# A change to a kernel

A Trainium2 kernel in raw Bass. Each change is traced through the code before it is run; then its result is given, and at the end why.

## The inputs

From the reference program:

~~~python
D_MODEL = 1024
BATCH = 1
SEQ = 1024
DEPTH = 1
CHUNK = 64
NORM_EPS = 1e-6
HG_HEADS = 4
HG_DK = 128
HG_DV = 128
HG_KEY = HG_HEADS * HG_DK
HG_VAL = HG_HEADS * HG_DV
GLA_HEADS = 4
GLA_DK = 64
GLA_DV = 128
GLA_KEY = GLA_HEADS * GLA_DK
GLA_VAL = GLA_HEADS * GLA_DV
GLA_RANK = 16
GLA_TAU = 16.0
ML_HEADS = 4
ML_DK = 64
ML_DV = 128
ML_KEY = ML_HEADS * ML_DK
ML_VAL = ML_HEADS * ML_DV
CONV_K = 4
D_MIX = HG_VAL + GLA_VAL + ML_VAL
SEGMENTS = (
    ("hg_q", HG_KEY), ("hg_f", HG_KEY), ("hg_i", HG_VAL), ("hg_z", HG_VAL),
    ("gla_q", GLA_KEY), ("gla_k", GLA_KEY), ("gla_v", GLA_VAL), ("gla_a", GLA_RANK), ("gla_z", GLA_VAL),
    ("ml_q", ML_KEY), ("ml_k", ML_KEY), ("ml_v", ML_VAL), ("ml_i", ML_HEADS), ("ml_f", ML_HEADS),
    ("ml_o", ML_VAL), ("ml_z", ML_VAL),
)
N_IN = (3 * HG_KEY + HG_VAL) - HG_KEY + HG_VAL + (2 * GLA_KEY + 2 * GLA_VAL + GLA_RANK) + (2 * ML_KEY + 3 * ML_VAL + 2 * ML_HEADS)
_first_inputs = first_inputs
RET_HEADS = 4
def setup_inputs(seed=0):
    out = dict(first_inputs(seed))
    for name, value in second_inputs(seed + 1).items():
        if name != "x":
            out[name + "_2"] = value
    for name, value in third_inputs(seed + 2).items():
        if name != "x":
            out[name + "_3"] = value
    return out
def setup_inputs(seed=0):
    import zlib
    import numpy as np
    out = dict(_drawn_inputs(seed))
    spreads = {}
    factors = {}
    for name, (base, spread) in spreads.items():
        noise = np.random.default_rng([zlib.crc32(name.encode()), seed]).standard_normal(out[name].shape)
        drawn = base * np.exp(spread * noise) if base else spread * noise
        out[name] = jnp.asarray(drawn.astype(out[name].dtype))
    for name, factor in factors.items():
        out[name] = (out[name] * factor).astype(out[name].dtype)
    return out
~~~

## The kernel

This version passes the check below. Parts that the changes do not touch are left out, as marked.

~~~python
from contextlib import ExitStack
import numpy as np
import concourse.bass as bass
from concourse import mybir
from concourse.alu_op_type import AluOpType as ALU
ACT = mybir.ActivationFunctionType
F32 = mybir.dt.float32
U32 = mybir.dt.uint32
P = 128
T = 1024
D = 1024
KD = D // P
C = 128
NCH = T // C
NORM_EPS = 1e-6
LN_EPS = 1e-5
# ... lines 17 to 23 left out
class Chain:
    def __init__(self, eng, sem, base=0):
        self.eng, self.sem, self.base, self.k = eng, sem, base, 0
    def __call__(self, ins):
        self.k += 1
        ins.then_inc(self.sem, 1)
        self.eng.wait_ge(self.sem, self.base + self.k)
    def ends(self, per):
        assert self.k == per, (self.k, per)
# ... lines 33 to 39 left out
def chunks(ap, n=NCH):
    return ap.rearrange("p (c t) -> p c t", c=n)
class Stage:
# ... lines 43 to 54 left out
    def sb(self, name, shape, dt=F32):
        return self.ctx.enter_context(self.nc.sbuf_tensor(f"{self.name}_{name}", shape, dt))
    def sem(self, name):
        self.sems.append(self.nc.alloc_semaphore(f"{self.name}_{name}"))
        return self.sems[-1]
    def block(self):
        block = self.ctx.enter_context(self.nc.Block())
        @block.gpsimd
        def _(pool):
            for s in Stage.ended:
                pool.sem_clear(s)
        return block
class Core:
    pass
def pair(core, n):
    return core.ps[:, n * T:(n + 1) * T]
def project_half(pe, out, w, h, half, m=P, c0=0, nk=KD):
    t = slice(half * 512, half * 512 + 512)
    for k in range(nk):
        ins = pe.matmul(out[0:m, t], w[:, k * P + c0:k * P + c0 + m], h[:, k, t], start=(k == 0), stop=(k == nk - 1))
    return ins
def project_features(pe, out, w, h, m=P, c0=0, nk=KD):
    for half in range(2):
        ins = project_half(pe, out, w, h, half, m, c0, nk)
    return ins
# ... lines 80 to 82 left out
        ins = pe.matmul(o, h[:, k, c * C:c * C + C], w[:, k * P:k * P + P],
                        start=(k == 0), stop=(k == nk - 1 and bias is None))
    if bias is not None:
        ins = pe.matmul(o, ones[0:1, :], bias, start=False, stop=True)
# ... lines 87 to 89 left out
        ins = project_chunk(pe, out, w, h, c, ones, bias, nk)
# ... lines 91 to 100 left out
class Filler:
    def __init__(self, core, st, name, pair_n, wt, first, park, park_first, kinds, ring=2):
        self.core, self.wt, self.first, self.park, self.park_first = core, wt, first, park, park_first
# ... lines 104 to 108 left out
        self.done, self.kept = st.sem(name + "_done"), st.sem(name + "_kept")
    def load(self, sp, u, head=False):
        for i in range(self.n):
            at = (self.first + i) * P if head else sp.snap(u * (self.n * P) + (self.first + i) * P)
            if not head or i >= self.ring:
                sp.wait_ge(self.done, u * self.n + (i + 1 - self.ring))
            src = self.wt[at:at + P, :] if head else self.wt[bass.ds(at, P), :]
            sp.dma_start(self.w[:, i % self.ring, :], src).then_inc(self.loaded[i % self.ring], 16)
    def multiply(self, pe, u, i, part=0, parts=1):
        s, (layout, _, bias) = i % self.ring, self.kinds[i]
# ... lines 119 to 127 left out
        else:
            row = self.core.brow[0:1, bass.ds(u * P + bias, P)]
            for c in range(part * NCH // parts, (part + 1) * NCH // parts):
# ... lines 131 to 136 stand in the diff
        if i >= self.ring:
            act.wait_ge(self.stored[s], u * (16 * self.n // self.ring) + 16 * (i // self.ring))
        kw = {"bias": self.core.col_at(bias, u)} if layout == "features" and bias else {}
# ... lines 140 to 142 left out
        act.dma_start(self.park[bass.ds(at, P), :], self.kept_sb[:, s, :]).then_inc(self.stored[s], 16)
    def begin(self, act):
        act.sem_inc(self.kept, 1)
    def end(self, act, u):
        for s in range(self.ring):
            act.wait_ge(self.stored[s], u * (16 * self.n // self.ring) + 16 * (self.n // self.ring))
def load_input(core, x_dram):
    nc = core.nc
    with Stage(nc, "ldx") as st:
# ... lines 152 to 154 left out
        block = st.block()
        @block.sync
        def _(sp):
            for c in range(NCH):
                if c >= 2:
                    sp.wait_ge(turned, c - 1)
                sp.dma_start(xin[:, c % 2, :], x_dram[c * P:(c + 1) * P, :]).then_inc(loaded[c % 2], 16)
# ... lines 162 to 172 left out
        def _(dve):
# ... lines 174 to 185 stand in the diff
                if k >= 2:
                    act.wait_ge(summed, k - 1)
                act.activation(sq[:, k % 2, :], src[:, k, :], ACT.Square).then_inc(squared, 1)
            act.wait_ge(summed, KD)
            act.activation(rstd[:, :], pair(core, 0), ACT.Sqrt, bias=core.const(eps)).then_inc(rooted, 1)
        @block.tensor
        def _(pe):
            for k in range(KD):
                pe.wait_ge(squared, k + 1)
                for half in range(2):
                    ins = pe.matmul(pair(core, 0)[:, half * 512:half * 512 + 512], core.mean_d[:, :],
                                    sq[:, k % 2, half * 512:half * 512 + 512],
                                    start=(k == 0), stop=(k == KD - 1))
                ins.then_inc(summed, 1)
        @block.vector
        def _(dve):
            dve.wait_ge(rooted, 1)
            step = Chain(dve, normed)
            step(dve.reciprocal(rstd[:, :], rstd[:, :]))
            for k in range(KD):
                dve.scalar_tensor_tensor(dst[:, k, :], src[:, k, :], core.col(gain, k), rstd[:, :],
                                         ALU.mult, ALU.mult)
def out_projection(core, name, y, nk, wt, dst, gate=None):
    with Stage(core.nc, name) as st:
        w = st.sb("w", [P, 2, nk * P])
        loaded = [st.sem("w_loaded0"), st.sem("w_loaded1")]
        done, added = st.sem("projected"), st.sem("added")
        block = st.block()
        @block.sync
        def _(sp):
            for s in range(2):
                sp.dma_start(w[:, s, :], wt[s * P:(s + 1) * P, :]).then_inc(loaded[s], 16)
            with sp.Fori(1, KD // 2) as i:
                for s in range(2):
                    sp.wait_ge(done, 2 * i + (s - 1))
                    sp.dma_start(w[:, s, :], wt[bass.ds(i * (2 * P) + s * P, P), :]).then_inc(loaded[s], 16)
        @block.tensor
        def _(pe):
            with pe.Fori(0, KD // 2) as i:
                for s in range(2):
                    pe.wait_ge(loaded[s], 16 * i + 16)
                    pe.wait_ge(added, 2 * i + (s + 1))
                    project_features(pe, pair(core, s), w[:, s, :], y, nk=nk).then_inc(done, 1)
        @block.vector
        def _(dve):
            dve.sem_inc(added, 2)
            with dve.Fori(0, KD // 2) as i:
                for s in range(2):
                    dve.wait_ge(done, 2 * i + (s + 1))
                    o = dst[:, bass.ds(2 * i + s, 1), :].rearrange("p a t -> p (a t)")
                    dve.tensor_tensor(o, pair(core, s), o, ALU.add).then_inc(added, 1)
# ... lines 237 to 241 left out
        block = st.block()
        @block.tensor
        def _(pe):
            for c in range(NCH):
                if c >= 2:
                    pe.wait_ge(copied, c - 1)
                for k in range(KD):
                    ins = pe.transpose(pair(core, c % 2)[:, k * P:(k + 1) * P],
                                       src[:, k, c * C:(c + 1) * C], core.ident[:, :])
                ins.then_inc(turned, 1)
        @block.vector
        def _(dve):
            for c in range(NCH):
                dve.wait_ge(turned, c + 1)
                if c >= 2:
                    dve.wait_ge(stored[c % 2], 16 * (c // 2))
                dve.tensor_copy(rows[:, c % 2, :], pair(core, c % 2)).then_inc(copied, 1)
        @block.sync
        def _(sp):
            for c in range(NCH):
                sp.wait_ge(copied, c + 1)
                sp.dma_start(out_dram[c * P:(c + 1) * P, :], rows[:, c % 2, :]).then_inc(stored[c % 2], 16)
            for s in range(2):
                sp.wait_ge(stored[s], 16 * (NCH // 2))
# ... lines 266 to 269 left out
def flat(ap):
    return ap.rearrange("p a t -> p (a t)")
def gla_gates(core, wt, tile, w_a2, gl):
    with Stage(core.nc, "glagate") as st:
# ... lines 274 to 277 left out
        w_loaded, a2_loaded, a_done, a_kept, logit_done, mag_ready, softened, dve_step, act_step = (
            st.sem(n) for n in ("w_loaded", "a2_loaded", "a_done", "a_kept", "logit_done", "mag_ready",
                                "softened", "dve_step", "act_step"))
        block = st.block()
        @block.sync
        def _(sp):
            sp.dma_start(w[:, :], wt[tile * P:(tile + 1) * P, :]).then_inc(w_loaded, 16)
            sp.dma_start(wa2[:, :], w_a2).then_inc(a2_loaded, 16)
# ... lines 286 to 323 left out
        dve_step, exped, shifted = st.sem("dve_step"), st.sem("exped"), st.sem("shifted")
        block = st.block()
# ... lines 326 to 338 left out
        def _(act):
            act.wait_ge(shifted, 1)
            act.activation(e[:, :], e[:, :], ACT.Exp).then_inc(exped, 1)
def vector_decay_branch(core, name, nsub, units, wt, first, col_q, col_k, col_z, brow, wcol, y, gl=None):
# ... lines 343 to 353 left out
        att = st.sb("att", [P, nsub, T])
        state = st.sb("state", [P, NCH, nsub * P])
        ktok, sq = qs[:, 0, :], qs[:, 1, :]
        S = {n: st.sem(n) for n in (
            "proj_done", "evacuated", "unit_free", "qk_ready", "gate_ready", "log_ready", "expo_ready", "expd",
            "factors", "level_done", "att_kept", "keys_turned", "keys_kept", "update_done", "state_ready",
            "out_done", "squared", "mean_done", "rooted", "dve_step", "passed")}
        A, B = [pair(core, 0), pair(core, 1)], [pair(core, 2), pair(core, 3)]
# ... lines 362 to 364 left out
        block = st.block()
        @block.sync
        def _(sp):
            load_tiles(sp, core, st, wt, w, loaded, S["proj_done"], first, nt, units)
# ... lines 369 to 490 left out
                    dve.tensor_scalar(k[:, :], b[:, :], -1.0, 1.0, ALU.mult, ALU.add).then_inc(S["gate_ready"], 1)
# ... lines 492 to 540 left out
def ml_gates(core, wt, tile, rows_dram, cols):
    H = 4
# ... lines 543 to 546 left out
        w_loaded, proj_done, mag_ready, softened, b_ready, exped, turned, dve_step, act_step, stored, copied = (
            st.sem(n) for n in ("w_loaded", "proj_done", "mag_ready", "softened", "b_ready", "exped", "turned",
                                "dve_step", "act_step", "stored", "copied"))
        block = st.block()
        @block.sync
        def _(sp):
            sp.dma_start(w[:, :], wt[tile * P:(tile + 1) * P, :]).then_inc(w_loaded, 16)
            sp.wait_ge(exped, 1)
            for n, r in enumerate((b, eb, em)):
                sp.dma_start(rows_dram[n * H:(n + 1) * H, :], r[:, :]).then_inc(stored, 16)
            sp.wait_ge(stored, 48)
# ... lines 558 to 602 left out
def mlstm_branch(core, wt, first, rows_dram, cols, y):
    order = ["q", "k", "v0", "v1", "o0", "o1", "z0", "z1"]
    nt, ring, units, nsub, H = len(order), 4, 2, 2, 4
    colv = cols[:, :].rearrange("p (n c h) -> p n c h", n=3, c=NCH)
    with Stage(core.nc, "ml") as st:
# ... lines 608 to 616 left out
        att = st.sb("att", [P, nsub, T])
# ... lines 618 to 620 left out
        S = {n: st.sem(n) for n in (
            "proj_done", "evacuated", "unit_free", "conv_done", "silu_done", "qk_ready", "expo_ready", "expd",
            "prod_done", "att_ready", "keys_turned", "keys_kept", "update_done", "state_ready", "out_done",
            "h_ready", "squared", "mean_done", "rooted", "dve_step")}
        A, B = [pair(core, 0), pair(core, 1)], [pair(core, 2), pair(core, 3)]
# ... lines 626 to 629 left out
        block = st.block()
# ... lines 631 to 701 left out
        def _(act):
            with act.Fori(0, units) as u:
                for t, what in enumerate(order):
# ... lines 705 to 711 left out
                    else:
                        n = int(what[1])
                        dst = og[:, n, :] if what[0] == "o" else flat(y[:, bass.ds(u * nsub + n, 1), :])
                        ins = act.activation(dst, src, ACT.Sigmoid if what[0] == "o" else ACT.Silu,
                                             bias=core.col_at("ml_" + what[0], u * nsub + n))
# ... lines 717 to 801 left out
def block_1(core, d):
    with Stage(core.nc, "b1") as st:
        core.hT = st.sb("hT", [P, KD, T])
        core.brow = st.sb("brow", [1, 3 * 512])
        y = st.sb("y", [P, 4, T])
        with Stage(core.nc, "b1row") as s2:
            got = s2.sem("brow_loaded")
            block = s2.block()
            @block.sync
            def _(sp):
                sp.dma_start(core.brow[:, :], d["b1_vrow"]).then_inc(got, 16)
                sp.wait_ge(got, 16)
# ... lines 814 to 827 left out
    rms_norm(core, "fin1", core.xT, "final_norm_w", core.xT)
RH, RDK, RDV = 4, 256, 512
CW = 31
# ... lines 831 to 837 stand in the diff
        return s, s + P
    out = []
# ... lines 840 to 849 stand in the diff
    idx = np.arange(C, dtype=f)
    zeta = np.exp(lg[:, None] * (f(C - 1.0) - idx)).astype(f) * f(RDK ** -0.5)
    out = [("norm_gain_2", i["norm_gain_2"][0]), ("conv_b_2", i["conv_dw_b_2"][0]),
# ... lines 853 to 856 left out
def lay_out_2(i, d):
    f = np.float32
    d["w2"] = in_tiles(i["w_in_2"][0], tile_order_2())
    d["wret"] = out_tiles(i["w_ret_proj_2"][0])
    d["wconv"] = out_tiles(i["w_conv_proj_2"][0])
    d["wo2"] = out_tiles(i["w_out_2"][0])
# ... lines 863 to 869 left out
    dec = np.where(diff >= 0, np.exp(lg[:, None, None] * np.maximum(diff, 0)), 0).astype(f) * f(RDK ** -0.5)
# ... lines 871 to 930 stand in the diff
                sp.dma_start(w[:, s, :], wt[s * P:(s + 1) * P, :]).then_inc(w_loaded[s], 16)
                sp.dma_start(sg[:, s, :], gates[(first + s) * P:(first + s + 1) * P, :]).then_inc(g_loaded[s], 16)
            with sp.Fori(1, KD // 2) as i:
                for s in range(2):
                    sp.wait_ge(done, 2 * i + (s - 1))
                    sp.dma_start(w[:, s, :], wt[bass.ds(i * (2 * P) + s * P, P), :]).then_inc(w_loaded[s], 16)
                    sp.wait_ge(added, 2 * i + (s + 1))
# ... lines 938 to 943 stand in the diff
                    pe.wait_ge(added, 2 * i + (s + 1))
                    project_features(pe, pair(core, s), w[:, s, :], y, nk=nk).then_inc(done, 1)
        @block.vector
        def _(dve):
            dve.sem_inc(added, 2)
            with dve.Fori(0, KD // 2) as i:
                step = Chain(dve, dve_step, i * 2)
                for s in range(2):
                    dve.wait_ge(g_loaded[s], 16 * i + 16)
                    dve.wait_ge(done, 2 * i + (s + 1))
                    o = flat(dst[:, bass.ds(2 * i + s, 1), :])
                    if accumulate:
                        step(dve.tensor_tensor(sg[:, s, :], pair(core, s), sg[:, s, :], ALU.mult))
                        dve.tensor_tensor(o, o, sg[:, s, :], ALU.add).then_inc(added, 1)
                    else:
                        dve.tensor_tensor(o, pair(core, s), sg[:, s, :], ALU.mult).then_inc(added, 1)
                step.ends(2 if accumulate else 0)
def retention_branch(core, wt, d):
    order = ["q0", "q1", "k0", "k1", "v0", "v1", "v2", "v3", "g0", "g1", "g2", "g3"]
    nt, ring, units, NV = len(order), 4, RH, RDV // P
    with Stage(core.nc, "ret") as st:
        w = st.sb("w", [P, ring, D])
# ... lines 966 to 973 stand in the diff
        R = st.sb("R", [P, 2, 2 * RDV])
        turn = ktok[:, :, :].rearrange("p c d -> p (c d)").rearrange("p (a t) -> p a t", a=2)
        sq = v[:, :, :, :].rearrange("p c n d -> p (c n d)").rearrange("p (n t) -> p n t", n=NV)
        S = {n: st.sem(n) for n in (
# ... lines 978 to 984 stand in the diff
            sp.dma_start(rope[:, :, :].rearrange("p a t -> p (a t)"), d["c_rope"]).then_inc(S["tables"], 16)
            sp.dma_start(tab[:, :, :, :].rearrange("p a h t -> p (a h t)"), d["c_ret"]).then_inc(S["tables"], 16)
            sp.sem_inc(S["o_free"], 1)
            for t in range(nt):
# ... lines 989 to 994 stand in the diff
            with sp.Fori(1, units) as u:
                for t in range(nt):
                    sp.wait_ge(S["proj_done"], u * nt + (t + 1 - ring))
                    if t == ring:
# ... lines 999 to 1004 stand in the diff
            sp.wait_ge(S["o_ready"], units)
            for j in range(NV):
                at = ((units - 1) * NV + j) * P
                sp.dma_start(d["o_park"][at:at + P, :], o[:, j, :]).then_inc(S["stored"], 16)
            sp.wait_ge(S["stored"], 16 * NV * units)
        @block.tensor
        def _(pe):
            with pe.Fori(0, units) as u:
                pe.wait_ge(S["unit_free"], u + 1)
                for t, what in enumerate(order):
# ... lines 1015 to 1017 left out
                    project = project_tokens if what[0] == "v" else project_features
                    project(pe, B[t % 2], w[:, t % ring, :], core.hT).then_inc(S["proj_done"], 1)
                pe.wait_ge(S["roped"], u * 2 + 2)
# ... lines 1021 to 1027 stand in the diff
                    for c in range(NCH):
# ... lines 1029 to 1034 stand in the diff
                for c in range(NCH):
                    cs = slice(c * C, c * C + C)
                    if c < NCH - 1:
                        if c >= 2:
                            pe.wait_ge(S["r_ready"], u * (NCH - 1) + (c - 1))
                        for i in range(2):
# ... lines 1041 to 1068 stand in the diff
                    src, n = B[t % 2], int(what[1])
                    if what[0] == "v":
# ... lines 1071 to 1076 left out
                for i in range(2):
                    wait_alone(act, S["keys_turned"], u * 2 + (i + 1), S["passed"])
                    act.activation(ktok[:, :, i * P:(i + 1) * P], chunks(B[i]), ACT.Copy,
# ... lines 1080 to 1092 stand in the diff
            dve.sem_inc(S["unit_free"], 1)
            dve.wait_ge(S["tables"], 32)
            with dve.Fori(0, units) as u:
                step = Chain(dve, S["dve_step"], u * per)
                for n, x in enumerate((q, k)):
# ... lines 1098 to 1101 left out
                    step(dve.tensor_tensor(x[:, 1, :], x[:, 1, :], rope[:, 0, :], ALU.mult))
                    dve.tensor_tensor(x[:, 0, :], x[:, 0, :], turn[:, 0, :], ALU.subtract)
# ... lines 1104 to 1110 stand in the diff
                dve.tensor_tensor(qc, qc, tab[:, 1, bass.ds(u, 1), :].to_broadcast([P, 2 * NCH, C]), ALU.mult) \
                    .then_inc(S["q_decayed"], 1)
                for c in range(NCH - 1):
# ... lines 1114 to 1116 left out
                    else:
                        dve.wait_ge(S["out_done"], u * NCH + c)
                        ins = dve.scalar_tensor_tensor(R[:, (c + 1) % 2, :], R[:, c % 2, :],
                                                       core.col_at("gamma_chunk", u), B[c % 2], ALU.mult, ALU.add)
# ... lines 1121 to 1127 stand in the diff
                for j in range(NV):
                    ins = dve.scalar_tensor_tensor(o[:, j, :], o[:, j, :], core.col_at("ret_gn", u * NV + j),
# ... lines 1130 to 1133 left out
                dve.sem_inc(S["unit_free"], 1)
                step.ends(per)
def conv_branch(core, wt, first, uT, gate):
    nt = 3
    with Stage(core.nc, "conv") as st:
        w = st.sb("w", [P, nt, D])
        loaded = [st.sem(f"w_loaded{t}") for t in range(nt)]
        sg, val = st.sb("sg", [P, T]), st.sb("val", [P, T])
        pad = st.sb("pad", [P, CW - 1 + T])
        proj_done, evacuated, consumed, dve_step = (st.sem(n) for n in ("proj_done", "evacuated", "consumed", "dve_step"))
        block = st.block()
        @block.sync
        def _(sp):
            load_tiles(sp, core, st, wt, w, loaded, proj_done, first, nt, KD)
        @block.tensor
        def _(pe):
            with pe.Fori(0, KD) as u:
                for t in range(nt):
                    pe.wait_ge(loaded[t], 16 * u + 16)
                    pe.wait_ge(evacuated, u * nt + (t + 1))
                    project_features(pe, pair(core, t), w[:, t, :], core.hT).then_inc(proj_done, 1)
# ... lines 1155 to 1178 left out
def conv_norm(core, uT, gate):
    with Stage(core.nc, "cnorm") as st:
        sq, rstd = st.sb("sq", [P, 2, T]), st.sb("rstd", [P, T])
        mean_done, centred, squared, summed, rooted, scaled, activated, dve_step = (
            st.sem(n) for n in ("mean_done", "centred", "squared", "summed", "rooted", "scaled", "activated", "dve_step"))
        block = st.block()
# ... lines 1185 to 1198 left out
        def _(act):
# ... lines 1200 to 1206 left out
            for k in range(KD):
                act.wait_ge(scaled, k + 1)
                act.activation(uT[:, k, :], uT[:, k, :], ACT.Silu, bias=core.col("ln_b_2", k)).then_inc(activated, 1)
        @block.vector
        def _(dve):
            step = Chain(dve, dve_step)
            dve.wait_ge(mean_done, 1)
            for k in range(KD):
                dve.tensor_tensor(uT[:, k, :], uT[:, k, :], pair(core, 0), ALU.subtract).then_inc(centred, 1)
            dve.wait_ge(rooted, 1)
# ... lines 1217 to 1220 left out
            for k in range(KD):
                dve.wait_ge(activated, k + 1)
                dve.tensor_tensor(uT[:, k, :], uT[:, k, :], gate[:, k, :], ALU.mult)
# ... lines 1224 to 1250 stand in the diff
                 ("g_sb", D), ("g_ssd", D), ("g_rw", D)])
SB_TILE, SSD_TILE, SSD_UNIT, RW_LO, RW_TILE, GATE3 = 0, 16, 19, 35, 36, 52
def tile_order_3():
    def tile(name, n):
        s = SEG3[name][0] + n * P
        return s, min(s + P, SEG3[name][1])
# ... lines 1257 to 1278 left out
def lay_out_3(i, d):
# ... lines 1280 to 1285 left out
    same = s // 64 == t // 64
# ... lines 1287 to 1302 stand in the diff
    order = ["q", "k", "v", "g"]
    nt, units = 4, 4
    steps = [(b, sub) for b in reversed(range(NCH)) for sub in range(2)]
    NS = len(steps)
    with Stage(core.nc, "sb") as st:
        w = st.sb("w", [P, nt, D])
        loaded = [st.sem(f"w_loaded{t}") for t in range(nt)]
        q, k = st.sb("q", [P, T]), st.sb("k", [P, T])
        v = st.sb("v", [P, NCH, P])
        neg, soft, keep, later, att = (st.sb(n, [P, 2, T]) for n in ("neg", "soft", "keep", "later", "att"))
        diag = st.sb("diag", [P, 2, C])
        zeros = st.sb("zeros", [P, 512])
        S = {n: st.sem(n) for n in (
            "proj_done", "evacuated", "unit_free", "q_scaled", "z_done", "mag_ready", "softened", "keep_ready",
            "sum_done", "att_expd", "att_ready", "out_done", "dve_step", "act_step")}
        Z, O = [pair(core, 0), pair(core, 1)], pair(core, 2)
        fill = Filler(core, st, "xz", 3, wt, SSD_UNIT, xz_park, 0, [("features", ACT.Copy, None), ("features", ACT.Silu, None)] * 2)
# ... lines 1320 to 1322 left out
        block = st.block()
# ... lines 1324 to 1449 left out
def ssd_gates(core, wt, rows_dram, cols, bt, ct, btok, cb):
    H = SSH
# ... lines 1452 to 1454 left out
        raw, mag, dt, cs, ec, de = (st.sb(n, [H, T]) for n in ("raw", "mag", "dt", "cs", "ec", "de"))
# ... lines 1456 to 1460 left out
        block = st.block()
        @block.sync
        def _(sp):
            for n in range(3):
                sp.dma_start(w[:, n, :], wt[(SSD_TILE + n) * P:(SSD_TILE + n + 1) * P, :]).then_inc(w_loaded, 16)
            sp.wait_ge(exped, 1)
            sp.dma_start(rows_dram[0:H, :], cs[:, :]).then_inc(stored, 16)
            sp.dma_start(rows_dram[H:2 * H, :], ec[:, :]).then_inc(stored, 16)
            sp.wait_ge(stored, 32)
# ... lines 1470 to 1542 left out
def ssd_branch(core, xz_park, rows_dram, cols, ct, btok, cb, y):
    units, per_group, H = 8, 4, SSH
    colv = cols[:, :].rearrange("p (n c h) -> p n c h", n=3, c=NCH)
    with Stage(core.nc, "ssd") as st:
# ... lines 1547 to 1550 left out
        att, cdec = (st.sb(n, [P, 2, T]) for n in ("att", "cdec"))
        state = st.sb("state", [P, NCH, P])
        S = {n: st.sem(n) for n in (
            "unit_done", "out_free", "conv_done", "activated", "expo_ready", "expd", "att_ready",
            "x_turned", "x_ready", "update_done", "state_ready", "out_done", "dve_step")}
        loaded, z_loaded = [st.sem("loaded0"), st.sem("loaded1")], [st.sem("z_loaded0"), st.sem("z_loaded1")]
        A, _, X, U = (pair(core, n) for n in range(4))
        def g_rows(g):
            return slice(g * 64, g * 64 + 64)
        block = st.block()
# ... lines 1561 to 1609 left out
        def _(act):
            with act.Fori(0, units) as u:
                act.wait_ge(S["conv_done"], u + 1)
                act.activation(xs[:, :], xs[:, :], ACT.Silu, bias=core.col_at("ssd_cb", u)).then_inc(S["activated"], 1)
                for sub in range(2):
                    act.wait_ge(S["expo_ready"], u * 2 + (sub + 1))
                    act.activation(att[:, sub, :], att[:, sub, :], ACT.Exp).then_inc(S["expd"], 1)
# ... lines 1617 to 1678 left out
        w_loaded, done, kept, mixed, step_sem, out = (st.sem(n) for n in ("w_loaded", "done", "kept", "mixed", "dve_step", "out"))
        block = st.block()
        @block.sync
        def _(sp):
            sp.dma_start(w[:, :], wt[RW_LO * P:(RW_LO + 1) * P, :]).then_inc(w_loaded, 16)
        @block.tensor
        def _(pe):
            pe.wait_ge(w_loaded, 16)
            project_features(pe, pair(core, 0), w, core.hT).then_inc(done, 1)
        @block.scalar
        def _(act):
            act.wait_ge(done, 1)
            act.activation(raw[:, 1:], pair(core, 0), ACT.Copy).then_inc(kept, 1)
            act.wait_ge(mixed, 1)
            act.activation(lo[0:64, :], lo[0:64, :], ACT.Tanh).then_inc(out, 1)
        @block.vector
        def _(dve):
            step = Chain(dve, step_sem)
            step(dve.memset(raw[:, 0:1], 0.0))
            dve.wait_ge(kept, 1)
            step(dve.tensor_tensor(delta[:, :], raw[:, 0:T], raw[:, 1:], ALU.subtract))
            dve.scalar_tensor_tensor(lo[:, :], delta[:, :], core.col("mu_lo", 0), raw[:, 1:], ALU.mult, ALU.add) \
                .then_inc(mixed, 1)
def rwkv_branch(core, wt, w_up, lo, F, y, gate_park):
    order = ["r", "k", "v", "g"]
    nt, units = 4, 4
# ... lines 1705 to 1722 left out
        S = {n: st.sem(n) for n in (
            "up_loaded", "proj_done", "evacuated", "unit_free", "raw_free", "mixed", "silu_done", "low_done", "low_kept",
            "kk_raw", "squared", "normed", "rooted", "bonus_in", "bonus_done", "cum_ready", "expd", "factors", "turned", "tok_ready",
            "prods", "prods2", "kept", "level_a", "y_done", "y_kept", "xyx", "x_ready", "w_done", "w_kept",
            "u_done", "u_kept", "sa_done", "sa_ready", "m_done", "m_ready", "out_done", "out_kept",
            "mean_done", "centred", "sq2", "var_done", "rooted2", "dve_step", "passed")}
# ... lines 1729 to 2026 left out
def block_3(core, d):
    nc = core.nc
    with Stage(nc, "b3") as st:
# ... lines 2030 to 2033 left out
        with Stage(nc, "consts3") as s2:
            got = s2.sem("consts_loaded")
            block = s2.block()
            @block.sync
            def _(sp):
# ... lines 2039 to 2046 stand in the diff
            rwkv_branch(core, d["w3"], d["w_up"], lo, core.xT, y, d["gate_park"])
            weighted_projection(core, "yrw", y, 4, d["wrw"], d["gate_park"], 2 * KD, core.xT, False)
# ... lines 2049 to 2052 left out
        with Stage(nc, "ssds") as s2:
            y = s2.sb("y", [P, KD, T])
            with Stage(nc, "ssdp") as s3:
                cols = s3.sb("cols", [P, 3 * NCH * SSH])
                bt, ct, btok, cb = (s3.sb("bt", [P, T]), s3.sb("ct", [P, T]), s3.sb("btok", [P, NCH, P]),
                                    s3.sb("cb", [P, 2, T]))
# ... lines 2059 to 2066 stand in the diff
                 ("gla_v", 512), ("gla_a", 16), ("gla_z", 512), ("ml_q", 256), ("ml_k", 256), ("ml_v", 512),
                 ("ml_i", 4), ("ml_f", 4), ("ml_o", 512), ("ml_z", 512)])
def tile_order_1():
    def tile(name, n):
        s = SEG1[name][0] + n * P
        return s, min(s + P, SEG1[name][1])
# ... lines 2073 to 2147 left out
def build(nc, d, out, index, blocks=(1, 2, 3)):
# ... lines 2149 to 2151 left out
    with ExitStack() as ctx:
        core.ps = ctx.enter_context(nc.psum_tensor("ps", [P, 8 * 512], F32))
        core.xT = ctx.enter_context(nc.sbuf_tensor("xT", [P, KD, T], F32))
# ... lines 2155 to 2162 left out
        with Stage(nc, "consts") as st:
            got = st.sem("consts_loaded")
            block = st.block()
            @block.sync
            def _(sp):
                for n in names:
                    sp.dma_start(tiles[n][:, :], d["c_" + n]).then_inc(got, 16)
                sp.dma_start(core.level_mask[:, :, :].rearrange("p l t -> p (l t)"), d["c_level_mask"]).then_inc(got, 16)
                sp.dma_start(core.cols[:, :], d["cols"]).then_inc(got, 16)
                sp.wait_ge(got, 16 * (len(names) + 2))
# ... lines 2173 to 2194 left out
~~~

## The check

Each version is built for the chip and then run in the instruction-level simulator with its race detector on. The run must end, and the outputs must be finite and agree with the reference within bounds. A version can fail by a data race, a semaphore race, a deadlock, NaN or inf, wrong values, a read of memory that it has not written, or a refusal by the build. The simulator fills memory that was never written with NaN and refuses most reads of bytes that still belong to an earlier tile.

## Change 1, to the kernel above

~~~diff
--- before.py
+++ after.py
@@ -131,6 +131,9 @@
                 ins = project_chunk(pe, self.out, w, h, c, self.core.ones, row)
         if part == parts - 1:
             ins.then_inc(self.done, 1)
+    def advance(self, pe, u, begin, end):
+        for n in range(begin, end):
+            self.multiply(pe, u, n // 16, n % 16, 16)
     def keep(self, act, u, i):
         s, (layout, func, bias) = i % self.ring, self.kinds[i]
         act.wait_ge(self.done, u * self.n + (i + 1))
@@ -174,12 +177,18 @@
             for c in range(NCH):
                 dve.wait_ge(turned, c + 1)
                 dve.tensor_copy(core.xT[:, :, c * C:(c + 1) * C], chunks(pair(core, c % 2))).then_inc(kept, 1)
-def rms_norm(core, name, src, gain, dst, eps=NORM_EPS):
+def rms_norm(core, name, src, gain, dst, eps=NORM_EPS, park=None):
     with Stage(core.nc, name) as st:
         sq = st.sb("sq", [P, 2, T])
         rstd = st.sb("rstd", [P, T])
-        squared, summed, rooted, normed = (st.sem(n) for n in ("squared", "summed", "rooted", "normed"))
+        squared, summed, rooted, normed, parked = (st.sem(n) for n in ("squared", "summed", "rooted", "normed", "parked"))
         block = st.block()
+        @block.sync
+        def _(sp):
+            if park is not None:
+                for k in range(KD):
+                    sp.dma_start(park[k * P:(k + 1) * P, :], src[:, k, :]).then_inc(parked, 16)
+                sp.wait_ge(parked, 16 * KD)
         @block.scalar
         def _(act):
             for k in range(KD):
@@ -831,7 +840,7 @@
 SEG2 = segments([("val", D), ("glu", D), ("gate", D), ("q", RH * RDK), ("k", RH * RDK), ("v", RH * RDV),
                  ("rg", RH * RDV), ("ga", D), ("gb", D)])
 RET_TILES = 12
-GB_TILE, CONV_TILE, GA_TILE = RH * RET_TILES, RH * RET_TILES + KD, RH * RET_TILES + KD + 3 * KD
+GATE_TILE, CONV_TILE = RH * RET_TILES, RH * RET_TILES + 2 * KD
 def tile_order_2():
     def tile(name, n):
         s = SEG2[name][0] + n * P
@@ -840,10 +849,10 @@
     for h in range(RH):
         out += [tile("q", 2 * h), tile("q", 2 * h + 1), tile("k", 2 * h), tile("k", 2 * h + 1)]
         out += [tile(n, 4 * h + j) for n in ("v", "rg") for j in range(4)]
-    out += [tile("gb", e) for e in range(KD)]
+    out += [tile(n, e) for n in ("gb", "ga") for e in range(KD)]
     for e in range(KD):
         out += [tile("glu", e), tile("val", e), tile("gate", e)]
-    return out + [tile("ga", e) for e in range(KD)]
+    return out
 def columns_2(i):
     f = np.float32
     lg = np.log1p(-np.exp2(f(-5.0) - np.arange(RH, dtype=f))).astype(f)
@@ -871,60 +880,24 @@
     xi = np.exp(lg[:, None] * (idx + 1)).astype(f)
     d["c_ret"] = np.concatenate([dec.transpose(1, 0, 2).reshape(P, RH * C),
                                  np.broadcast_to(xi.reshape(1, RH * C), (P, RH * C))], 1)
-def gated_projection(core, name, y, nk, wt, wg, first_g, h, dst, accumulate):
-    with Stage(core.nc, name) as st:
-        w, g = st.sb("w", [P, 2, nk * P]), st.sb("g", [P, 2, D])
-        sg = st.sb("sg", [P, 2, T])
-        w_loaded = [st.sem("w_loaded0"), st.sem("w_loaded1")]
-        g_loaded = [st.sem("g_loaded0"), st.sem("g_loaded1")]
-        done, gate_ready, added, dve_step = (st.sem(n) for n in ("projected", "gate_ready", "added", "dve_step"))
-        block = st.block()
-        @block.sync
-        def _(sp):
-            for s in range(2):
-                sp.dma_start(g[:, s, :], wg[(first_g + s) * P:(first_g + s + 1) * P, :]).then_inc(g_loaded[s], 16)
-                sp.dma_start(w[:, s, :], wt[s * P:(s + 1) * P, :]).then_inc(w_loaded[s], 16)
-            with sp.Fori(1, KD // 2) as i:
-                for s in range(2):
-                    sp.wait_ge(done, 2 * i + (s - 1))
-                    sp.dma_start(g[:, s, :], wg[bass.ds(i * (2 * P) + (first_g + s) * P, P), :]).then_inc(g_loaded[s], 16)
-                    sp.dma_start(w[:, s, :], wt[bass.ds(i * (2 * P) + s * P, P), :]).then_inc(w_loaded[s], 16)
-        @block.tensor
-        def _(pe):
-            with pe.Fori(0, KD // 2) as i:
-                for s in range(2):
-                    pe.wait_ge(g_loaded[s], 16 * i + 16)
-                    pe.wait_ge(w_loaded[s], 16 * i + 16)
-                    pe.wait_ge(added, 2 * i + (s + 1))
-                    project_features(pe, pair(core, 2 + s), g[:, s, :], h)
-                    project_features(pe, pair(core, s), w[:, s, :], y, nk=nk).then_inc(done, 1)
-        @block.scalar
-        def _(act):
-            with act.Fori(0, KD // 2) as i:
-                for s in range(2):
-                    act.wait_ge(done, 2 * i + (s + 1))
-                    act.activation(sg[:, s, :], pair(core, 2 + s), ACT.Sigmoid).then_inc(gate_ready, 1)
-        @block.vector
-        def _(dve):
-            dve.sem_inc(added, 2)
-            with dve.Fori(0, KD // 2) as i:
-                step = Chain(dve, dve_step, i * 2)
-                for s in range(2):
-                    dve.wait_ge(gate_ready, 2 * i + (s + 1))
-                    o = flat(dst[:, bass.ds(2 * i + s, 1), :])
-                    if accumulate:
-                        step(dve.tensor_tensor(sg[:, s, :], pair(core, s), sg[:, s, :], ALU.mult))
-                        dve.tensor_tensor(o, o, sg[:, s, :], ALU.add).then_inc(added, 1)
-                    else:
-                        dve.tensor_tensor(o, pair(core, s), sg[:, s, :], ALU.mult).then_inc(added, 1)
-                step.ends(2 if accumulate else 0)
-def weighted_projection(core, name, y, nk, wt, gates, first, dst, accumulate):
+def weighted_projection(core, name, y, nk, wt, gates, first, dst, accumulate, back=None,
+                        y_dram=None):
     with Stage(core.nc, name) as st:
         w, sg = st.sb("w", [P, 2, nk * P]), st.sb("sg", [P, 2, T])
         w_loaded = [st.sem("w_loaded0"), st.sem("w_loaded1")]
         g_loaded = [st.sem("g_loaded0"), st.sem("g_loaded1")]
-        done, added, dve_step = (st.sem(n) for n in ("projected", "added", "dve_step"))
+        done, added, dve_step, back_loaded, y_loaded = (
+            st.sem(n) for n in ("projected", "added", "dve_step", "back_loaded", "y_loaded"))
         block = st.block()
+        @block.scalar
+        def _(act):
+            if y_dram is not None:
+                for n in range(nk):
+                    act.dma_start(y[:, n, :], y_dram[n * P:(n + 1) * P, :]).then_inc(y_loaded, 16)
+            if back is not None:
+                for k in range(KD):
+                    act.dma_start(back[0][:, k, :], back[1][k * P:(k + 1) * P, :]).then_inc(back_loaded, 16)
+                act.wait_ge(back_loaded, 16 * KD)
         @block.sync
         def _(sp):
             for s in range(2):
@@ -938,6 +911,8 @@
                     sp.dma_start(sg[:, s, :], gates[bass.ds(i * (2 * P) + (first + s) * P, P), :]).then_inc(g_loaded[s], 16)
         @block.tensor
         def _(pe):
+            if y_dram is not None:
+                pe.wait_ge(y_loaded, 16 * nk)
             with pe.Fori(0, KD // 2) as i:
                 for s in range(2):
                     pe.wait_ge(w_loaded[s], 16 * i + 16)
@@ -966,8 +941,8 @@
         loaded = [st.sem(f"w_loaded{t}") for t in range(ring)]
         rope = st.sb("rope", [P, 2, T])
         tab = st.sb("tab", [P, 2, RH, C])
-        q, k = st.sb("q", [P, 2, T]), st.sb("k", [P, 2, T])
-        v = st.sb("v", [P, NCH, NV, P])
+        q, k = core.xT[:, 0:2, :], core.xT[:, 2:4, :]
+        v = core.xT[:, 4:8, :].rearrange("p a t -> p (a t)").rearrange("p (c n d) -> p c n d", c=NCH, n=NV)
         g, o = st.sb("g", [P, NV, T]), st.sb("o", [P, NV, T])
         att = st.sb("att", [P, T])
         ktok = st.sb("ktok", [P, NCH, RDK])
@@ -978,7 +953,10 @@
             "tables", "proj_done", "evacuated", "unit_free", "roped", "prod_done", "att_ready", "q_decayed",
             "keys_turned", "keys_kept", "update_done", "r_ready", "out_done", "o_kept", "mean_done", "centred",
             "squared", "var_done", "rooted", "o_ready", "stored", "o_free", "dve_step", "passed")}
-        A, B = [pair(core, 0), pair(core, 1)], [pair(core, 2), pair(core, 3)]
+        A, B = pair(core, 0), [pair(core, 2), pair(core, 3)]
+        fill = Filler(core, st, "gates", 1, wt, GATE_TILE, d["gate_park"], 0, [("features", ACT.Sigmoid, None)] * (2 * KD // units))
+        cut = [8, 24]
+        per_chunk_parts = (cut[1] - cut[0]) // NCH
         block = st.block()
         @block.sync
         def _(sp):
@@ -989,6 +967,7 @@
                 if t >= ring:
                     sp.wait_ge(S["proj_done"], t + 1 - ring)
                 sp.dma_start(w[:, t % ring, :], wt[t * P:(t + 1) * P, :]).then_inc(loaded[t % ring], 16)
+            fill.load(sp, 0, True)
             def store(u):
                 for j in range(NV):
                     sp.dma_start(d["o_park"][bass.ds(u * (NV * P) + j * P, P), :], o[:, j, :]).then_inc(S["stored"], 16)
@@ -999,6 +978,7 @@
                         sp.wait_ge(S["o_ready"], u)
                         store(u - 1)
                     sp.dma_start(w[:, t % ring, :], wt[bass.ds(u * (nt * P) + t * P, P), :]).then_inc(loaded[t % ring], 16)
+                fill.load(sp, u)
                 stored = sp.snap(u * (16 * NV))
                 sp.wait_ge(S["stored"], stored)
                 sp.sem_inc(S["o_free"], 1)
@@ -1021,7 +1001,7 @@
                 for c in range(NCH):
                     cs = slice(c * C, c * C + C)
                     for i in range(2):
-                        ins = pe.matmul(A[0][:, cs], k[:, i, cs], q[:, i, cs], start=(i == 0), stop=(i == 1))
+                        ins = pe.matmul(A[:, cs], k[:, i, cs], q[:, i, cs], start=(i == 0), stop=(i == 1))
                 ins.then_inc(S["prod_done"], 1)
                 pe.wait_ge(S["evacuated"], u * nt + nt)
                 for i in range(2):
@@ -1029,6 +1009,7 @@
                         cs = slice(c * C, c * C + C)
                         ins = pe.transpose(B[i][:, cs], k[:, i, cs], core.ident[:, :])
                     ins.then_inc(S["keys_turned"], 1)
+                fill.advance(pe, u, 0, cut[0])
                 pe.wait_ge(S["keys_kept"], u * 2 + 2)
                 pe.wait_ge(S["att_ready"], u + 1)
                 pe.wait_ge(S["q_decayed"], u + 1)
@@ -1041,28 +1022,31 @@
                             ins = pe.matmul(B[c % 2][:, i * RDV:(i + 1) * RDV], ktok[:, c, i * P:(i + 1) * P],
                                             v[:, c, :, :].rearrange("p n d -> p (n d)"), start=True, stop=True)
                         ins.then_inc(S["update_done"], 1)
+                    fill.advance(pe, u, cut[0] + c * per_chunk_parts, cut[0] + (c + 1) * per_chunk_parts)
                     if c >= 2:
                         pe.wait_ge(S["o_kept"], u * NCH + (c - 1))
                     if c >= 1:
                         pe.wait_ge(S["r_ready"], u * (NCH - 1) + c)
                     for j in range(NV):
-                        dst = A[0][:, (c % 2) * 512 + j * P:(c % 2) * 512 + (j + 1) * P]
+                        dst = A[:, (c % 2) * 512 + j * P:(c % 2) * 512 + (j + 1) * P]
                         ins = pe.matmul(dst, v[:, c, j, :], att[:, cs], start=True, stop=(c == 0))
                         if c >= 1:
                             for i in range(2):
                                 ins = pe.matmul(dst, R[:, c % 2, i * RDV + j * P:i * RDV + (j + 1) * P],
                                                 q[:, i, cs], start=False, stop=(i == 1))
                     ins.then_inc(S["out_done"], 1)
-                for src, ready, n, done in ((o, "o_kept", NCH, "mean_done"), (sq, "squared", 1, "var_done")):
+                for src, ready, n, done, end in ((o, "o_kept", NCH, "mean_done", 3 * 16), (sq, "squared", 1, "var_done", 4 * 16)):
                     pe.wait_ge(S[ready], u * n + n)
                     for half in range(2):
                         for j in range(NV):
-                            ins = pe.matmul(A[1][:, half * 512:half * 512 + 512], core.mean_v[:, :],
+                            ins = pe.matmul(A[:, half * 512:half * 512 + 512], core.mean_v[:, :],
                                             src[:, j, half * 512:half * 512 + 512],
                                             start=(j == 0), stop=(j == NV - 1))
                     ins.then_inc(S[done], 1)
+                    fill.advance(pe, u, cut[1] if n > 1 else 3 * 16, end)
         @block.scalar
         def _(act):
+            fill.begin(act)
             with act.Fori(0, units) as u:
                 for t, what in enumerate(order):
                     act.wait_ge(S["proj_done"], u * nt + (t + 1))
@@ -1080,13 +1064,19 @@
                                    scale=core.col_at("zeta", u)).then_inc(S["keys_kept"], 1)
                 act.wait_ge(S["o_free"], u + 1)
                 for c in range(NCH):
+                    if c == (16 - cut[0]) // per_chunk_parts - 1:
+                        fill.keep(act, u, 0)
                     act.wait_ge(S["out_done"], u * NCH + (c + 1))
-                    src = A[0][:, (c % 2) * 512:(c % 2) * 512 + 512].rearrange("p (n t) -> p n t", n=NV)
+                    src = A[:, (c % 2) * 512:(c % 2) * 512 + 512].rearrange("p (n t) -> p n t", n=NV)
                     act.activation(o[:, :, c * C:c * C + C], src, ACT.Copy).then_inc(S["o_kept"], 1)
+                fill.keep(act, u, 1)
                 act.wait_ge(S["centred"], u + 1)
                 act.activation(sq, o[:, :, :], ACT.Square).then_inc(S["squared"], 1)
+                fill.keep(act, u, 2)
                 act.wait_ge(S["var_done"], u + 1)
-                act.activation(att[:, :], A[1], ACT.Sqrt, bias=core.const(LN_EPS)).then_inc(S["rooted"], 1)
+                act.activation(att[:, :], A, ACT.Sqrt, bias=core.const(LN_EPS)).then_inc(S["rooted"], 1)
+                fill.keep(act, u, 3)
+                fill.end(act, u)
         @block.vector
         def _(dve):
             per = 2 * 2 + 2
@@ -1104,7 +1094,7 @@
                     dve.tensor_tensor(x[:, 1, :], x[:, 1, :], turn[:, 1, :], ALU.add).then_inc(S["roped"], 1)
                     dve.wait_ge(S["roped"], u * 2 + (n + 1))
                 dve.wait_ge(S["prod_done"], u + 1)
-                dve.tensor_tensor(chunks(att[:, :]), chunks(A[0]),
+                dve.tensor_tensor(chunks(att[:, :]), chunks(A),
                                   tab[:, 0, bass.ds(u, 1), :].to_broadcast([P, NCH, C]), ALU.mult) \
                     .then_inc(S["att_ready"], 1)
                 qc = q[:, :, :].rearrange("p a (c t) -> p (a c) t", t=C)
@@ -1121,7 +1111,7 @@
                     ins.then_inc(S["r_ready"], 1)
                     dve.wait_ge(S["r_ready"], u * (NCH - 1) + (c + 1))
                 dve.wait_ge(S["mean_done"], u + 1)
-                dve.tensor_tensor(o[:, :, :], o[:, :, :], A[1].unsqueeze(1).to_broadcast([P, NV, T]), ALU.subtract) \
+                dve.tensor_tensor(o[:, :, :], o[:, :, :], A.unsqueeze(1).to_broadcast([P, NV, T]), ALU.subtract) \
                     .then_inc(S["centred"], 1)
                 dve.wait_ge(S["rooted"], u + 1)
                 step(dve.reciprocal(att[:, :], att[:, :]))
@@ -1224,27 +1214,20 @@
 def block_2(core, d):
     with Stage(core.nc, "b2") as st:
         core.hT = st.sb("hT", [P, KD, T])
-        rms_norm(core, "rms2", core.xT, "norm_gain_2", core.hT)
+        rms_norm(core, "rms2", core.xT, "norm_gain_2", core.hT, park=d["x_park"])
+        mixed = core.xT
         retention_branch(core, d["w2"], d)
-        mixed = st.sb("mixed", [P, KD, T])
         with Stage(core.nc, "retout") as s2:
             o = s2.sb("o", [P, RH * RDV // P, T])
-            with Stage(core.nc, "oload") as s3:
-                got = s3.sem("o_loaded")
-                block = s3.block()
-                @block.sync
-                def _(sp):
-                    for n in range(RH * RDV // P):
-                        sp.dma_start(o[:, n, :], d["o_park"][n * P:(n + 1) * P, :]).then_inc(got, 16)
-                    sp.wait_ge(got, 16 * (RH * RDV // P))
-            gated_projection(core, "yb", o, RH * RDV // P, d["wret"], d["w2"], GB_TILE, core.hT, mixed, False)
+            weighted_projection(core, "yb", o, RH * RDV // P, d["wret"], d["gate_park"], 0, mixed, False, y_dram=d["o_park"])
         with Stage(core.nc, "convs") as s2:
             uT, gate = s2.sb("uT", [P, KD, T]), s2.sb("gate", [P, KD, T])
             conv_branch(core, d["w2"], CONV_TILE, uT, gate)
             conv_norm(core, uT, gate)
-            gated_projection(core, "ya", uT, KD, d["wconv"], d["w2"], GA_TILE, core.hT, mixed, True)
-        out_projection(core, "o2", mixed, KD, d["wo2"], core.xT)
-    rms_norm(core, "fin2", core.xT, "final_gain_2", core.xT)
+            weighted_projection(core, "ya", uT, KD, d["wconv"], d["gate_park"], KD, mixed, True,
+                                back=(core.hT, d["x_park"]))
+        out_projection(core, "o2", mixed, KD, d["wo2"], core.hT)
+        rms_norm(core, "fin2", core.hT, "final_gain_2", core.xT)
 SBW, SSH, RWW = 512, 16, 512
 SEG3 = segments([("sb_q", SBW), ("sb_k", SBW), ("sb_v", SBW), ("sb_g", SBW), ("z", D), ("xs", D), ("bm", P), ("cm", P),
                  ("dt", SSH), ("r", RWW), ("k", RWW), ("v", RWW), ("rw_g", RWW), ("lo", P),
@@ -1287,16 +1270,6 @@
     d["c_mat3"] = np.concatenate([same, same / 64.0, s >= t], 1).astype(np.float32)
     level0 = level_masks()[:, 0, :]
     d["c_mask3"] = np.concatenate([s < t, s <= t, level0.T], 1).astype(np.float32)
-def park(core, src, dram, back=False):
-    with Stage(core.nc, "unpark" if back else "park") as st:
-        moved = st.sem("moved")
-        block = st.block()
-        @block.sync
-        def _(sp):
-            for k in range(KD):
-                a, b = dram[k * P:(k + 1) * P, :], src[:, k, :]
-                sp.dma_start(*((b, a) if back else (a, b))).then_inc(moved, 16)
-            sp.wait_ge(moved, 16 * KD)
 def spans(lo):
     return [(max(lo, h * 512), h * 512 + 512) for h in range(2) if lo < h * 512 + 512]
 def stick_breaking_branch(core, wt, y, xz_park):
@@ -2039,8 +2012,7 @@
                 sp.dma_start(mats[:, :, :].rearrange("p a b -> p (a b)"), d["c_mat3"]).then_inc(got, 16)
                 sp.dma_start(masks[:, :, :].rearrange("p a b -> p (a b)"), d["c_mask3"]).then_inc(got, 16)
                 sp.wait_ge(got, 32)
-        rms_norm(core, "rms3", core.xT, "norm_g_3", core.hT)
-        park(core, core.xT, d["x_park"])
+        rms_norm(core, "rms3", core.xT, "norm_g_3", core.hT, park=d["x_park"])
         with Stage(nc, "rws") as s2:
             y, lo = s2.sb("y", [P, 4, T]), s2.sb("lo", [P, T])
             rwkv_low_rank(core, d["w3"], lo)
@@ -2059,8 +2031,8 @@
                 ssd_gates(core, d["w3"], d["ssd_rows"], cols, bt, ct, btok, cb)
                 ssd_branch(core, d["xz_park"], d["ssd_rows"], cols, ct, btok, cb, y)
             rms_norm(core, "rms_ssd", y, "ssd_ng", y)
-            weighted_projection(core, "yssd", y, KD, d["wssd"], d["gate_park"], KD, core.xT, True)
-        park(core, core.hT, d["x_park"], back=True)
+            weighted_projection(core, "yssd", y, KD, d["wssd"], d["gate_park"], KD, core.xT, True,
+                                back=(core.hT, d["x_park"]))
         out_projection(core, "o3", core.xT, KD, d["wo3"], core.hT)
         rms_norm(core, "fin3", core.hT, "final_g_3", core.xT)
 SEG1 = segments([("hg_q", 512), ("hg_f", 512), ("hg_i", 512), ("hg_z", 512), ("gla_q", 256), ("gla_k", 256),
~~~

### Trace

1. Hunks in order.
- `Filler.advance`: multiplies parts `begin..end` of 16, touching sem `done`.
- `rms_norm(park=)`: new sync DMAs of `src` to DRAM, sem `parked`.
- `GATE_TILE`, `CONV_TILE`, `tile_order_2`: tile order becomes gb, ga, conv.
- `gated_projection` is removed. `weighted_projection` gains scalar-queue loads with `back_loaded` and `y_loaded`.
- `retention_branch`: q, k, v become views of `core.xT`; `A` becomes pair 0 only; a Filler uses pair 1; `fill.load`, `advance`, `keep` and `end` are inserted on SP, PE and ACT; mean and variance move to `A`.
- `block_2`: `mixed` is `core.xT`, and the output goes through `core.hT`.
- `park` is removed. `block_3` uses the `park=` and `back=` arguments.

2. Tile indices. `GATE_TILE` = 4*12 = 48 and `CONV_TILE` = 48+16 = 64. The order emits 48 retention tiles, 8 gb, 8 ga, then 24 conv tiles, which agrees. The filler has n = 2*8//4 = 4 kinds per unit, so four units cover 16 tiles at rows (48 + 4u + i)*P. gb is parked at tiles 0..7 and ga at 8..15, matching `first` 0 for "yb" and KD for "ya".

3. Parking in `rms_norm`. Does anything overwrite `src` while the DMAs read it? In rms2 and rms3 the destination is `core.hT`, and `sp.wait_ge(parked, 16 * KD)` = 128 is the full count of eight DMAs. Only that total is waited for, so sharing one semaphore leaves no partial value in use. The xT bytes may then be reused for q, k, v.

4. Views. q is xT[:,0:2,:], k is xT[:,2:4,:], and v covers 4*1024 = 8*4*128 elements of each partition row. The shapes fit, and the `p a (c t) -> p (a c) t` regrouping of q still has step 128, since T = 8*128.

5. PSUM. A is banks 0-1, the filler has 2-3, B has 4-7. Can the mean matmul overwrite outputs that have not been evacuated? It waits for `o_kept` u*8+8. Can the variance matmul overwrite the mean while DVE reads it? PE waits for `squared`, ACT issues that after `centred`, and DVE's subtraction increments `centred`. The next unit's products wait on `unit_free`, which DVE raises after `rooted`. These reuses are ordered.

6. Filler cadence on PE and ACT, unit 0.
- PE runs parts 0..7 before `keys_kept`, then two parts per chunk: c=0 has 8,9; c=3 has 14,15, so `done` = 1 at c=3.
- c=7 ends at part 24. After the mean matmuls come 24..48, so `done` = 2, then 3. After variance come 48..64, so `done` = 4.
- ACT calls `keep(act, u, 0)` when c == (16-8)//2-1 = 3, before it waits for the fourth `out_done`. PE issues parts 14,15 before its `o_kept` wait at c=3, so neither blocks the other.
- `keep` 1 follows the chunk loop, `keep` 2 follows the square, `keep` 3 follows the root. Each has its `done` from PE without a later ACT action. The lines inside `multiply` that wait for the load and for `kept` are left out.

7. SP in unit 0. After the 12 w loads, `fill.load(sp, 0, True)` issues tiles 0 and 1 freely, then waits `done` >= 1 for i=2 and >= 2 for i=3. ACT's wait `act.wait_ge(S["o_free"], u + 1)` asks for 1, which `sp.sem_inc(S["o_free"], 1)` gave before the loads. Unit 0 therefore proceeds to `done` = 4 and SP gets through to its `Fori(1, units)`.

8. SP in unit 1. Does the new `fill.load(sp, u)` sit ahead of something PE or ACT needs? The body's order is: twelve w loads, with `store(0)` at t=4 after `o_ready` 1; then `fill.load(sp, u)`; then `sp.wait_ge(S["stored"], stored)`; then `sp.sem_inc(S["o_free"], 1)`.
- The w loads wait at most for `proj_done` 12+8 = 20, which PE's projections reach.
- `fill.load`, u=1: the wait is `u * self.n + (i + 1 - self.ring)`. i=0 wants 3, i=1 wants 4, both met by unit 0. i=2 wants 5, i=3 wants 6.
- `done` = 5 needs part 15 of unit 1's tile 0, which PE issues at c=3.

9. PE and ACT in unit 1, followed to that point.
- ACT evacuates projections and keys, then stands at `act.wait_ge(S["o_free"], u + 1)` = 2. `o_free` is 1, since the second increment is behind SP's `fill.load`.
- PE: the prefix parts 0..7 run, c=0 runs parts 8,9 and its output, c=1 runs 10,11 and its output. At c=2 it issues parts 12,13, then waits `pe.wait_ge(S["o_kept"], u * NCH + (c - 1))` = 9.
- `o_kept` stands at 8 from unit 0. Only ACT's copy in unit 1 raises it, and ACT is held at `o_free`.
- PE never reaches c=3, so `done` stays 4 and SP's wait for 5 never passes.
The cycle is SP (`done` 5) on PE, PE (`o_kept` 9) on ACT, ACT (`o_free` 2) on SP. Even past i=2, i=3 would want `done` 6, which comes only after the mean matmuls and all eight `o_kept`. No other increment of `o_free` appears in the printed SP stream, and no schedule alters these counts.

10. Remaining places. In `weighted_projection`, `y_dram` loads are awaited in full on PE with 16*nk. `back` writes hT while the projection uses y, w, gates and xT; no printed reader of hT runs in that stage. `mixed` = xT is first written by "yb" with accumulate False, after retention's stage. None of this precedes the retention stall.

11. Weighing. Steps 2 to 7 turn up no earlier fault. The cycle in steps 8 and 9 is met on every schedule, in unit 1 of `retention_branch`, before any block 2 output exists. The forecast is a hang with SP, PE and ACT waiting on each other.

Verdict before the run: it deadlocks (chance of passing: 3 in 100).

### Result

The version deadlocked.

~~~text
DeadlockException: Deadlock detected!
simulate(): machine quiescent with 5 timeline(s) still parked — deadlock:
  Core 0: PE waits for ACT, ACT waits for SP, SP waits for PE.
  The program has branches, so an instruction said to be still to come may never run.
  Core 0: PE is stuck at I-4478 (RegisterAlu, just before kernel.py:1032): ret_o_kept (Sem250) is 8 and must be >= 9. ACT I-4764 (Activation, kernel.py:1071) adds 1 on each pass of its loop, and ACT is stuck in that loop at I-12118; 7 more instructions would add to it.
  Core 0: ACT is stuck at I-12118 (FusedRegOps, just before kernel.py:1071): ret_o_free (Sem102) is 1 and must be >= 2. SP I-3922 (EventSemaphore, just before kernel.py:988) would add 1, but comes 6 instructions after I-12105, where SP is stuck.
  Core 0: SP is stuck at I-12105 (FusedRegOps, just before kernel.py:116): ret_gates_done (Sem109) is 4 and must be >= 5. PE I-4496 (Matmult, kernel.py:126) adds 1 on each pass of its loop, and PE is stuck in that loop at I-4478; 3 more instructions would add to it.
  Core 0: PL is stuck at I-5051 (EventSemaphore, just before kernel.py:65): barrier_Pool_Activation_PE_DVE_SP_gather (Sem96) is 0 and must be >= 4. ACT I-5042 (Drain, just before kernel.py:896) would add 1, but comes 45 instructions after I-12118, where ACT is stuck; 83 more instructions would add to it.
  ... the rest is left out
~~~

## Trying a fix

Steps 8 and 9 of the trace found this cycle. PE lacks ret_o_kept 9 (it is 8), ACT lacks ret_o_free 2 (it is 1), and SP sits in fill.load at ret_gates_done 5 (it is 4), ahead of the o_free increment. SP must free o before that load.

~~~diff
--- before.py
+++ after.py
@@ -979,8 +979,8 @@
                         store(u - 1)
                     sp.dma_start(w[:, t % ring, :], wt[bass.ds(u * (nt * P) + t * P, P), :]).then_inc(loaded[t % ring], 16)
-                fill.load(sp, u)
                 stored = sp.snap(u * (16 * NV))
                 sp.wait_ge(S["stored"], stored)
                 sp.sem_inc(S["o_free"], 1)
+                fill.load(sp, u)
             sp.wait_ge(S["o_ready"], units)
             for j in range(NV):
~~~

In unit 1, o_free reaches 2 once store(0) has landed, which depends on o_ready 1 and not on the filler. Tiles 0 and 1 then load on done 3 and 4, both from unit 0; ACT copies, PE reaches done 5 and 6, and SP follows. PE may wait at part 0 for the later load, but nothing before that load needs the part. No count or space changes. A fault in later stages, hidden until now, is the remaining risk. Chance of passing: 89 in 100.

The patched version passed the check.

The pass confirms that nothing else in the patched version fails the check; it was not run on a chip. The one hunk was tested alone and cures the fault, since `o_free` now rises before any wait on `done` in that trip. The try's words "not on the filler" hold only for the new unit's tiles: `o_ready` 1 needs `rooted`, and ACT calls `fill.keep(act, u, 2)` before the root, so it does need the filler's `done` 3 from unit 0. It gives up some overlap: the unit's first gate tiles may no longer load while the store of `o` is in flight. That PE may wait at part 0 rests on left-out lines of `multiply`.

## Why change 1 failed

The rule comes from the code's counts and the message: a queue blocked in a wait does not issue its later increment. Before the change, SP waited in that loop only on `proj_done`, `o_ready` and `stored` before raising `o_free`, and none of these needs the new unit's copies of `o`. The waits belong to the program, so a chip would hang too (not run); the Trainium skill's page "Debugging Trainium Hangs" lists an unsatisfiable set of semaphore waits as a usual cause.

The trace in hindsight. The forecast was right, and steps 8 and 9 decided it. Step 6 leaned on left-out lines of `multiply` for the load and `kept` waits; the hang in unit 1, with `done` at 4, shows that unit 0 got through all four tiles. The pass of the patched version settles in the simulator the doubts of steps 2 to 5 and 10: tile order, xT views, bank reuse, `back` and `y_dram`. The trace named no second fault.

To carry over. When a prefetch that waits on a consumer's progress is added to an issuing queue, check which later increments on that queue the consumer needs before it can make that progress, and run the second loop trip with real counts.
